# A change to a kernel

A Trainium2 kernel in raw Bass. Each change is traced through the code before it is run; then its result is given, and at the end why.

## The inputs

From the reference program:

~~~python
D_MODEL = 1024
BATCH = 1
SEQ = 256
DEPTH = 2
N_EVEN = (DEPTH + 1) // 2
N_ODD = DEPTH // 2
SB_HEADS = 8
SB_HEAD_DIM = 64
SB_WIDTH = SB_HEADS * SB_HEAD_DIM
Q_BLOCK = 128
CONV_WIDTH = D_MODEL // 2
CONV_KERNEL = 31
EVEN_IN = 3 * SB_WIDTH + 2 * CONV_WIDTH
EVEN_MIX = SB_WIDTH + CONV_WIDTH
POOL_WINDOWS = (2, 4, 8, 16)
POOL_GROUP = D_MODEL // len(POOL_WINDOWS)
N_EXPERTS = 64
TOP_K = 8
N_GROUPS = 8
TOPK_GROUPS = 4
EXPERT_FF = 256
SHARED_FF = 256
ROUTED_SCALE = 2.5
MOE_BLOCK = 256
EPS = 1e-6
kernel_name = "hybrid_sb_conformer_pool_moe_adaln"
_drawn_inputs = setup_inputs
def setup_inputs(seed: int = 0) -> dict:
    key = jax.random.key(seed)
    ks = jax.random.split(key, 26)
    f32 = jnp.float32
    D = D_MODEL
    nrm = lambda k, shape, fan: jax.random.normal(k, shape, f32) * (fan ** -0.5)
    rnd = lambda k, shape, s: s * jax.random.normal(k, shape, f32)
    return {
        "x": jax.random.normal(ks[0], (BATCH, SEQ, D), f32),
        "c": jax.random.normal(ks[1], (BATCH, D), f32),
        "ada_w": rnd(ks[2], (DEPTH, D, 6 * D), 0.01),
        "ada_b": rnd(ks[3], (DEPTH, 6 * D), 0.02),
        "norm1_g": 1.0 + rnd(ks[4], (DEPTH, D), 0.05),
        "norm2_g": 1.0 + rnd(ks[5], (DEPTH, D), 0.05),
        "ev_w_in": nrm(ks[6], (N_EVEN, D, EVEN_IN), D),
        "ev_dw_w": nrm(ks[7], (N_EVEN, CONV_KERNEL, 1, CONV_WIDTH), CONV_KERNEL),
        "ev_dw_b": rnd(ks[8], (N_EVEN, CONV_WIDTH), 0.02),
        "ev_ln_g": 1.0 + rnd(ks[9], (N_EVEN, CONV_WIDTH), 0.05),
        "ev_ln_b": rnd(ks[10], (N_EVEN, CONV_WIDTH), 0.02),
        "ev_w_out": nrm(ks[11], (N_EVEN, EVEN_MIX, D), EVEN_MIX),
        "od_w_in": nrm(ks[12], (N_ODD, D, D), D),
        "od_w_grp": nrm(ks[13], (N_ODD, len(POOL_WINDOWS), POOL_GROUP, POOL_GROUP), POOL_GROUP),
        "od_scale": 1.0 + rnd(ks[14], (N_ODD, D), 0.1),
        "od_w_out": nrm(ks[15], (N_ODD, D, D), D),
        "moe_w_router": nrm(ks[16], (DEPTH, D, N_EXPERTS), D),
        "moe_bias": rnd(ks[17], (DEPTH, N_EXPERTS), 0.01),
        "moe_w1": nrm(ks[18], (DEPTH, N_EXPERTS, D, EXPERT_FF), D),
        "moe_w3": nrm(ks[19], (DEPTH, N_EXPERTS, D, EXPERT_FF), D),
        "moe_w2": nrm(ks[20], (DEPTH, N_EXPERTS, EXPERT_FF, D), EXPERT_FF),
        "sh_w1": nrm(ks[21], (DEPTH, D, SHARED_FF), D),
        "sh_w3": nrm(ks[22], (DEPTH, D, SHARED_FF), D),
        "sh_w2": nrm(ks[23], (DEPTH, SHARED_FF, D), SHARED_FF),
        "final_g": 1.0 + rnd(ks[24], (D,), 0.05),
    }
def setup_inputs(seed=0):
    import zlib
    import numpy as np
    out = dict(_drawn_inputs(seed))
    spreads = {}
    factors = {'norm1_g': 2.785, 'ev_dw_b': 5.718, 'ev_ln_g': 4.267, 'ev_ln_b': 19.397}
    for name, (base, spread) in spreads.items():
        noise = np.random.default_rng([zlib.crc32(name.encode()), seed]).standard_normal(out[name].shape)
        drawn = base * np.exp(spread * noise) if base else spread * noise
        out[name] = __import__('jax').numpy.asarray(drawn.astype(out[name].dtype))
    for name, factor in factors.items():
        out[name] = (out[name] * factor).astype(out[name].dtype)
    return out
~~~

## The kernel

This version passes the check below. Parts that the changes do not touch are left out, as marked.

~~~python
from contextlib import ExitStack
import concourse.bass as bass
from concourse import mybir
F32 = mybir.dt.float32
F32R = mybir.dt.float32r
I32 = mybir.dt.int32
ALU = mybir.AluOpType
ACT = mybir.ActivationFunctionType
AX_X = mybir.AxisListType.X
P = 128
D = 1024
T = 256
TC = T // P
KD = D // P
HEADS, DH = 8, 64
SBW = HEADS * DH
CW = D // 2
TAPS = 31
PADC = TAPS - 1
MC = CW // P
WINDOWS = (2, 4, 8, 16)
PADP = 16
E = 64
GROUPS, PER = 8, 8
TOPG = 4
FF = 256
ROUTED_SCALE = 2.5
EPS = 1e-6
BIG = 1e30
BLK = 64
NBLK = T // BLK
PAIRS = E // 2
ADA = 6 * D
UNIT = 2048
NSLOT = 12
UC = UNIT // KD
ADAC = ADA // PAIRS
HB = 256
TW = P + 4
LOG0 = 23
LIST = 64
GW = 2 * P
V_C, V_G1, V_G2, V_OS, V_DW, V_DB, V_LG, V_LB, V_N = 0, 8, 24, 40, 48, 172, 176, 180, 184
class Chain:
    def __init__(self, eng, sem):
        self.eng, self.sem, self.n = eng, sem, 0
    def step(self, ins):
        ins.then_inc(self.sem, 1)
        self.n += 1
        return self.n
    def wait(self, upto=None):
        self.eng.wait_ge(self.sem, self.n if upto is None else upto)
def trunk(nc, x_d, vec_d, ada_w, ada_b, ev_w_in, ev_w_out, od_w_in, od_w_grp, od_w_out,
          w_router, moe_bias, w1, w3, w2, s1, s3, s2, final_g, out_d):
    with ExitStack() as ctx:
        def sb(name, shape, dt=F32, where=ctx):
            return where.enter_context(nc.sbuf_tensor(name, shape, dt))
        def sem(name):
            return ctx.enter_context(nc.semaphore(name))
        PS = ctx.enter_context(nc.psum_tensor("PS", [P, 8, 512], F32))
        ring = sb("ring", [P, NSLOT, UNIT])
# ... lines 62 to 70 left out
        scl = sb("scl", [P, 2, KD])
        shf = sb("shf", [P, 2, KD])
# ... lines 73 to 76 left out
        before = sb("before", [P, P])
        ones = sb("ones", [P, P])
        slotno = sb("slotno", [P, E])
        idcol = sb("idcol", [P, 2, 4])
# ... lines 81 to 97 left out
        up = sb("up", [P, KD, PADP + T], where=mixer)
# ... lines 99 to 103 left out
        xh = sb("xh", [P, TC, KD, P], F32R)
        xl = sb("xl", [P, TC, KD, P], F32R)
# ... lines 106 to 109 left out
        xg = [xn[:].rearrange("p b (k s) -> p (b k) s", s=GW), xg1[:]]
        hot = sb("hot", [P, 2, TC, GW], F32R)
        idw = sb("idw", [P, 2, TC, TW], F32R)
        hotT = sb("hotT", [P, TC, TW], F32R)
        wslot = sb("wslot", [P, 1])
        hid = sb("hid", [P, FF])
        hidT = sb("hidT", [P, 2, P])
        yh = sb("yh", [P, D], F32R)
        yl = sb("yl", [P, D], F32R)
# ... lines 119 to 125 left out
        wsp = sb("wsp", [P, TC, 2, E], F32R)
# ... lines 127 to 134 left out
        where = sb("where", [P, TC, 1 + NBLK * E])
        need = sb("need", [P, 8])
        rank = sb("rank", [P, 4])
        pick = sb("pick", [P, 3, LIST])
        ctlf = sb("ctlf", [P, 2 * LIST + 1])
        ctl = sb("ctl", [P, 2 * LIST + 1], I32)
# ... lines 141 to 204 left out
        list_filled = sem("list_filled")
# ... lines 206 to 226 left out
                self.slotw_ready = sem(f"{tag}_slotw_ready")
                self.scattered = sem(f"{tag}_scattered")
        main = [Flow(f"main{l}") for l in range(2)]
        more = [Flow(f"more{l}") for l in range(2)]
        more_up_free = [sem(f"more{l}_up_free") for l in range(2)]
        more_down_free = [sem(f"more{l}_down_free") for l in range(2)]
        more_landed = [[sem(f"more{l}_landed{s}") for s in range(3)] for l in range(2)]
        PIECES = ([("gate", m) for m in range(4)] + [("val", m) for m in range(4)]
                  + [("v", i) for i in range(4)] + [("k", m) for m in range(4)] + [("q", m) for m in range(4)])
        NACT_EVEN = 16
        ADA_FOLDS = [0, 2, 4, 6] + list(range(8, 16))
        ADA_ROWS = [1, 3, 5, 7] + list(range(16, 24))
# ... lines 239 to 246 left out
        occupant = [None] * NSLOT
# ... lines 248 to 262 left out
        for l, units in enumerate((even_units, odd_units)):
# ... lines 264 to 274 left out
            rows.append(before_experts)
            for s in range(NSLOT):
                uses[s] += PAIRS // 2
                occupant[s] = "more" if s < 3 else (main[l].down_filled, PAIRS - 1 if s < 6 else PAIRS)
        def unit_source(unit):
            kind, l, i = unit
            if kind == "ada":
                return ada_w[l].rearrange("(p k) n -> p k n", k=KD)[:, :, i * UC:(i + 1) * UC]
            if kind == "in":
                w = ev_w_in if l == 0 else od_w_in
                return w.rearrange("(p k) n -> p k n", k=KD)[:, :, i * UC:(i + 1) * UC]
            if kind == "out":
                w = ev_w_out if l == 0 else od_w_out
                return w.rearrange("(i r p) n -> i p r n", r=2, p=P)[i]
            if kind == "grp":
                return od_w_grp.rearrange("g (r p) n -> p (g r) n", p=P)
            return (s1, s3, s2)[i][l].rearrange("(p k) n -> p (k n)", p=P)
        def slot_view(s, rows):
            return ring[:, s, :].rearrange("p (k n) -> p k n", k=rows)
        def piece_bank(i):
            return PS[:, (0, 1, 5, 6)[i % 4], 0:T]
        block = ctx.enter_context(nc.Block())
        @block.sync
        def _(sp):
            sp.dma_start(x[:], x_d.rearrange("(c p) d -> p c d", p=P)).then_inc(x_landed, 16)
            last_trips = []
            def wait_occupant(who):
                if who == "more":
                    sp.wait_ge(more[0].down_filled, last_trips[0])
                elif who is not None:
                    sp.wait_ge(*who)
            PAIR_ORDER = ((0, 0), (0, 1), (1, 0), (1, 1), (0, 2), (1, 2))
            def load_pair(l, par, it=None, prev=None):
                f = main[l]
                for hf, i in PAIR_ORDER:
                    s = 6 * par + 3 * hf + i
                    if it is None:
                        wait_occupant(prev[s])
                        e = 2 * par + hf
                    else:
                        e = it * 4 + (2 * par + hf)
                        sp.wait_ge(f.up_filled if i < 2 else f.down_filled, it * 2 + (par - 1))
                    sp.dma_start(ring[:, s, :],
                                 (w1, w3, w2)[i][l, bass.ds(e, 1)].rearrange("o (p k) n -> p (o k n)", p=P)
                                 ).then_inc(landed[s], 16)
            def load_ada_next(pair, par, first):
                if not first:
                    sp.wait_ge(adab_used, pair - 1)
                sp.dma_start(adab[par].rearrange("p (k n) -> p k n", k=KD),
                             ada_w[1].rearrange("(p k) n -> p k n", k=KD)[:, :, bass.ds(pair * ADAC, ADAC)]
                             ).then_inc(adab_landed[par], 16)
            for l in range(2):
# ... lines 327 to 350 left out
                        load_pair(l, par, it)
                        if l == 0:
                            load_ada_next(it * 2 + par, par, False)
                f = main[l]
                sp.wait_ge(ctl_ready, l + 1)
                trips = sp.value_load(ctl[0:1, 0:1], min_val=1, max_val=LIST)
                last_trips.append(trips)
                with sp.Fori(0, trips) as i:
                    e = sp.value_load(ctl[0:1, bass.ds(i + (1 + LIST), 1)], min_val=0, max_val=E - 1)
                    for n, w in enumerate((w1, w3, w2)):
                        if n != 1:
                            sp.wait_ge((more_up_free if n == 0 else more_down_free)[l], i + 1)
                        sp.dma_start(ring[:, n, :], w[l, bass.ds(e, 1)].rearrange("o (p k) n -> p (o k n)", p=P)
                                     ).then_inc(more_landed[l][n], 16)
            sp.wait_ge(stored, 16 * TC)
        @block.gpsimd
        def _(pool):
            made = [0]
            def const(ins):
                ins.then_inc(pool_const, 1)
                made[0] += 1
                pool.wait_ge(pool_const, made[0])
            def put(dst, cmp, base, pattern, mult, fill=0.0):
                const(nc.gpsimd.affine_select(out=dst, in_=dst, compare_op=cmp, fill=fill, base=base,
                                              pattern=pattern, channel_multiplier=mult))
# ... lines 376 to 411 left out
        def _(act):
            SMALL = 4
# ... lines 414 to 421 left out
            def square_sums(n):
                if n == 0:
                    act.wait_ge(x_landed, 16)
                for c in range(TC):
                    ins = nc.scalar.activation(xn[:, c, :], x[:, c, :], ACT.Square, scale=float(D) ** -0.5,
                                               accum_out=stat[:, c:c + 1])
                    own.step(ins)
                own.wait()
                nc.scalar.activation(stat[:, 2:4], stat[:, 0:2], ACT.Sqrt, bias=eps[:, 0:1]).then_inc(rms_ready, 1)
            def modulate(n):
                if n == 0:
                    act.wait_ge(params_ready, 1)
                else:
                    act.wait_ge(params_ready, n + 1)
                for k in range(KD):
                    act.wait_ge(xT_filled, KD * n + 2 * (k // 2) + 2)
                    nc.scalar.activation(hT[:, k, :], PS[:, k // 2, (k % 2) * HB:(k % 2) * HB + HB], ACT.Identity,
                                         scale=scl[:, n % 2, k:k + 1], bias=shf[:, n % 2, k:k + 1]
                                         ).then_inc(hT_ready, 1)
            def copy_gates(l):
                for g in range(2):
                    act.wait_ge(gate_filled, 2 * l + g + 1)
                    nc.scalar.copy(gates[:, g, :].rearrange("p (b n) -> p b n", b=2), PS[:, 5:7, :]
                                   ).then_inc(gate_ready, 1)
# ... lines 446 to 490 left out
            def gather_out(f, filled, gp, part):
                act.wait_ge(f.gather_filled, filled)
                for k in range(2 * part, 2 * part + 2):
                    ins = nc.scalar.activation(xg[gp][:, k, :], PS[:, 7, (k % 2) * GW:(k % 2 + 1) * GW],
                                               ACT.Identity, scale=scl[:, 1, k:k + 1], bias=shf[:, 1, k:k + 1])
                ins.then_inc(f.gather_taken, 1)
            def silu(f, pr, rows=P):
                act.wait_ge(f.up_filled, pr + (f.base + 1))
                nc.scalar.activation(hid[0:rows, :], PS[0:rows, 6, 0:FF], ACT.Silu).then_inc(f.silu_ready, 1)
            def turn_out(f, pr):
                act.wait_ge(f.turn_filled, pr + (f.base + 1))
                nc.scalar.copy(hotT[:], PS[:, 7, :].rearrange("p (c n) -> p c n", c=TC)[:, :, 0:TW]
                               ).then_inc(f.turn_taken, 1)
            def y_high(f, pr, rows=P):
                act.wait_ge(f.down_filled, pr + (f.base + 1))
                act.wait_ge(f.slotw_ready, pr + (f.base + 1))
                nc.scalar.activation(yh[0:rows, :].rearrange("p (b n) -> p b n", b=2), PS[0:rows, 4:6, :], ACT.Copy,
                                     scale=wslot[0:rows, 0:1]).then_inc(f.y_high, 1)
            def moe(l):
                square_sums(2 * l + 1)
                modulate(2 * l + 1)
                act.wait_ge(logits_filled, l + 1)
                nc.scalar.activation(sc[:], PS[:, 6, 0:TC * E].rearrange("p (c e) -> p c e", c=TC), ACT.Sigmoid
                                     ).then_inc(scores_ready, 1)
                act.wait_ge(shared_filled, l + 1)
                nc.scalar.activation(shs, PS[:, 4, :], ACT.Silu).then_inc(shared_silu, 1)
                f = main[l]
                for part in range(4):
                    gather_out(f, part + 1, 0, part)
                def pair(pr, n, more_to_come=True):
                    silu(f, pr)
                    if more_to_come:
                        for h in range(2):
                            gather_out(f, pr * 2 + (5 + h), 1 - n // 2, 2 * (n % 2) + h)
                    turn_out(f, pr)
                    y_high(f, pr)
                with act.Fori(0, PAIRS // 4 - 1) as it:
                    for n in range(4):
                        pair(it * 4 + n, n)
                for n in range(4):
                    pair(PAIRS - 4 + n, n, n < 2)
                g = more[l]
                act.wait_ge(ctl_ready, l + 1)
                trips = act.value_load(ctl[0:1, 0:1], min_val=1, max_val=LIST)
                with act.Fori(0, trips) as i:
                    act.wait_ge(g.gather_filled, i + 1)
                    for k in range(KD):
                        ins = nc.scalar.activation(xg[0][:, k, 0:BLK], PS[:, 7, k * BLK:(k + 1) * BLK], ACT.Identity,
                                                   scale=scl[:, 1, k:k + 1], bias=shf[:, 1, k:k + 1])
                    ins.then_inc(g.gather_taken, 1)
                    silu(g, i, BLK)
                    turn_out(g, i)
                    y_high(g, i, BLK)
            copy_gates(0)
            act.wait_ge(xn_ready, 2)
            moe(0)
# ... lines 547 to 567 left out
        def _(dve):
            own = Chain(dve, dve_step)
            V = nc.vector
# ... lines 571 to 616 left out
            def residual(l, which):
                dve.wait_ge(gate_ready, 2 * l + which + 1)
                for c in range(TC):
                    for h in range(2):
                        b = 2 * c + h
                        if which == 0:
                            dve.wait_ge(out_filled, 4 * l + b + 1)
                        cols = slice(h * 512, (h + 1) * 512)
                        own.step(V.tensor_tensor(xn[:, c, cols], PS[:, b, :], gates[:, which, cols], ALU.mult))
                for c in range(TC):
                    for h in range(2):
                        cols = slice(h * 512, (h + 1) * 512)
                        own.wait(own.n if (c, h) == (1, 1) else own.n - 3 + 2 * c + h)
                        ins = V.tensor_tensor(x[:, c, cols], x[:, c, cols], xn[:, c, cols], ALU.add)
                ins.then_inc(xn_ready, 1)
# ... lines 632 to 700 left out
            def block_list(l):
# ... lines 702 to 718 left out
                    ins = V.tensor_scalar(pick[0:E, b, :], slotno[0:E, :], rank[0:E, b:b + 1], None, ALU.is_equal)
                ins.then_inc(pick_ready, 1)
                dve.wait_ge(list_filled, l + 1)
                own.step(V.tensor_reduce(ctlf[0:1, 0:1], PS[0:1, 4, 256:259], AX_X, ALU.add))
                own.wait()
                own.step(V.tensor_scalar(ctl[0:1, 0:1], ctlf[0:1, 0:1], 1.0, None, ALU.max))
                V.tensor_copy(ctl[0:1, 1:1 + 2 * LIST], PS[0:1, 4, 8:8 + 2 * LIST]).then_inc(ctl_ready, 1)
            def one_hot(pr, n):
                for c in range(TC):
                    for hf in range(2):
                        o = (n % 2) * P + hf * BLK
                        ins = V.tensor_scalar(hot[:, n // 2, c, o:o + BLK], slotno[:],
                                              where[:, c, bass.ds(pr * 2 + (1 + hf), 1)], None, ALU.is_equal)
                return ins
# ... lines 733 to 735 left out
                                        wsp[:, c, :, bass.ds(pr * 2, 2)].bitcast(F32))
                return ins
            def one_hot_more(f, i):
                code = dve.value_load(ctl[0:1, bass.ds(i + 1, 1)], min_val=0, max_val=NBLK * E)
                e = dve.value_load(ctl[0:1, bass.ds(i + (1 + LIST), 1)], min_val=0, max_val=E - 1)
                for c in range(TC):
                    V.tensor_scalar(hot[:, 0, c, 0:BLK], slotno[:], where[:, c, bass.ds(code, 1)], None, ALU.is_equal)
                for c in range(TC):
                    ins = V.tensor_copy(idw[:, 0, c, P:TW].rearrange("p (s e) -> p s e", s=2)[:, :, 0:1],
                                        wsp[:, c, :, bass.ds(e, 1)].bitcast(F32))
                ins.then_inc(f.hot_ready, 1)
            def hidden(f, pr, rows=P):
                dve.wait_ge(f.silu_ready, pr + (f.base + 1))
                V.tensor_tensor(hid[0:rows, :], PS[0:rows, 6, FF:2 * FF], hid[0:rows, :], ALU.mult
                                ).then_inc(f.hidden_ready, 1)
                dve.wait_ge(f.hidT_filled, pr + (f.base + 1))
                V.tensor_copy(hidT[:, :, 0:rows], PS[:, 6, 0:2 * P].rearrange("p (m s) -> p m s", m=2)[:, :, 0:rows]
                              ).then_inc(f.hidT_taken, 1)
            def slot_weights(f, pr, halves=2):
                dve.wait_ge(f.turn_taken, pr + (f.base + 1))
                for hf in range(halves):
                    rows = slice(hf * BLK, (hf + 1) * BLK)
                    parts = hotT[rows, :, P + hf:TW:2].bitcast(F32)
                    ins = V.tensor_reduce(wslot[rows, :], parts, mybir.AxisListType.XY, ALU.add)
                ins.then_inc(f.slotw_ready, 1)
            def y_low(f, pr, rows=P):
                dve.wait_ge(f.y_high, pr + (f.base + 1))
                V.scalar_tensor_tensor(out=yl[0:rows, :].rearrange("p (b n) -> p b n", b=2), in0=PS[0:rows, 4:6, :],
                                       scalar=wslot[0:rows, 0:1],
                                       in1=yh[0:rows, :].bitcast(F32).rearrange("p (b n) -> p b n", b=2),
                                       op0=ALU.mult, op1=ALU.subtract).then_inc(f.y_split, 1)
            def fold_ada_next(pr, par):
                dve.wait_ge(adab_landed[par], (pr - par) * 8 + 16)
                wv = adab[par].rearrange("p (k n) -> p k n", k=KD)
                cols = acc[:, bass.ds(pr * ADAC, ADAC)]
                for k in range(KD):
                    if k:
                        dve.wait_ge(ada_step, pr * (KD - 1) + k)
                    ins = V.scalar_tensor_tensor(out=cols if k == KD - 1 else adat[:], in0=wv[:, k, :],
                                                 scalar=cond[:, k:k + 1], in1=cols if k == 0 else adat[:],
                                                 op0=ALU.mult, op1=ALU.add)
                    ins.then_inc(ada_step if k < KD - 1 else adab_used, 1)
            def moe(l):
                f = main[l]
                scale_x(2 * l + 1)
                route(l)
                for n in range(2):
                    slot_weight_columns(n, n)
                    one_hot(n, n).then_inc(f.hot_ready, 1)
                dve.wait_ge(shared_silu, l + 1)
                V.tensor_tensor(shid.rearrange("p m t -> p (m t)"), PS[:, 5, :], shs, ALU.mult
                                ).then_inc(shared_hidden, 1)
                for n in range(2, 4):
                    one_hot(n, n).then_inc(f.hot_ready, 1)
                block_list(l)
                def pair(pr, n, pairs_left=4):
                    hidden(f, pr)
                    if l == 0:
                        fold_ada_next(pr, n % 2)
                    slot_weights(f, pr)
                    if pairs_left > 1:
                        dve.wait_ge(f.turn_filled, pr + 1)
                        ins = slot_weight_columns(pr + 2, n % 2)
                        if pairs_left > 3:
                            ins = one_hot(pr + 4, n)
                        ins.then_inc(f.hot_ready, 1)
                    y_low(f, pr)
                if l == 0:
                    dve.wait_ge(bias_landed[1], 16)
                with dve.Fori(0, PAIRS // 4 - 1) as it:
                    for n in range(4):
                        pair(it * 4 + n, n)
                for n in range(4):
                    pair(PAIRS - 4 + n, n, 3 - n)
                g = more[l]
                trips = dve.value_load(ctl[0:1, 0:1], min_val=1, max_val=LIST)
                dve.wait_ge(f.turn_filled, PAIRS + f.base)
                own.step(V.memset(hot[:, 0, :, BLK:P].bitcast(F32), 0.0))
                own.wait()
                with dve.Fori(0, trips) as i:
                    one_hot_more(g, i)
                    hidden(g, i, BLK)
                    slot_weights(g, i, 1)
                    y_low(g, i, BLK)
                dve.wait_ge(g.scattered, trips)
                residual(l, 1)
            dve.wait_ge(cond_ready, 1)
            dve.wait_ge(bias_landed[0], 16)
# ... lines 824 to 934 left out
        def _(pe):
            M = nc.tensor.matmul
            def transposes(n):
                pe.wait_ge(xn_ready, 2 * n + 1)
                if n == 0:
                    pe.wait_ge(consts, 1)
                for k in range(KD):
                    for c in range(TC):
                        o = (k % 2) * HB + c * P
                        ins = nc.tensor.transpose(PS[:, k // 2, o:o + P], xn[:, c, k::KD], ident[:])
                    ins.then_inc(xT_filled, 1)
# ... lines 946 to 960 left out
            def landed_wait(unit):
                s, n = at[unit]
                pe.wait_ge(landed[s], n)
                return s
# ... lines 965 to 994 left out
            def gather(f, gp, part):
                for k in range(2 * part, 2 * part + 2):
                    o, n = (k % 2) * GW, 0
                    for c in range(TC):
                        for half in (xh, xl):
                            ins = M(PS[:, 7, o:o + GW], half[:, c, k, :], hot[:, gp, c, :],
                                    start=(n == 0), stop=(n == 3))
                            n += 1
                ins.then_inc(f.gather_filled, 1)
            def up(f, gp, first_slot, experts, freed=()):
                for slots in experts:
                    for _, sm, val in slots[0:2]:
                        pe.wait_ge(sm, val)
                for k in range(KD):
                    for hf, slots in enumerate(experts):
                        rows = slice(hf * BLK, (hf + 1) * BLK)
                        tokens = slice(first_slot + hf * BLK, first_slot + (hf + 1) * BLK)
                        s = slots[0][0]
                        w13 = ring[:, s:s + 2, :].rearrange("p j (k n) -> p j k n", k=KD)
                        ins = M(PS[rows, 6, :], xg[gp][:, k, tokens], w13[:, :, k, :], start=(k == 0), stop=(k == KD - 1))
                        if k == 0 and hf < len(freed):
                            ins.then_inc(freed[hf], 1)
                ins.then_inc(f.up_filled, 1)
            def turn_hidden(f, hidden_at):
                pe.wait_ge(f.hidden_ready, hidden_at)
                for m in range(2):
                    ins = nc.tensor.transpose(PS[:, 6, m * P:(m + 1) * P], hid[:, m::2], ident[:])
                ins.then_inc(f.hidT_filled, 1)
            def turn(f, n, gather_at, freed=None):
                pe.wait_ge(f.gather_taken, gather_at)
                o = (n % 2) * P
                for c in range(TC):
                    ins = M(PS[:, 7, c * HB:c * HB + TW], hot[:, n // 2, c, o:o + P], idw[:, n % 2, c, :],
                            start=True, stop=True)
                    if freed is not None and c == 0:
                        ins.then_inc(freed, 1)
                ins.then_inc(f.turn_filled, 1)
            def down(f, experts, hidden_at):
                pe.wait_ge(f.hidT_taken, hidden_at)
                for slots in experts:
                    pe.wait_ge(slots[2][1], slots[2][2])
                for h in range(2):
                    for j in range(2):
                        for hf, slots in enumerate(experts):
                            rows = slice(hf * BLK, (hf + 1) * BLK)
                            ins = M(PS[rows, 4 + h, :], hidT[:, j, rows],
                                    slot_view(slots[2][0], 2)[:, j, h * 512:(h + 1) * 512],
                                    start=(j == 0), stop=(j == 1))
                ins.then_inc(f.down_filled, 1)
            def scatter(f, split_at, rows=P, freed=None):
                pe.wait_ge(f.y_split, split_at)
                for c in range(TC):
                    for h in range(2):
                        for part in (yh, yl):
                            ins = M(PS[:, 2 * c + h, :], hotT[0:rows, c, 0:P], part[0:rows, h * 512:(h + 1) * 512],
                                    start=False, stop=False, skip_group_check=True)
                            if freed is not None:
                                ins.then_inc(freed, 1)
                                freed = None
                ins.then_inc(f.scattered, 1)
            def moe(l):
                n = 2 * l + 1
                transposes(n)
# ... lines 1058 to 1089 left out
                B = f.base
# ... lines 1091 to 1107 left out
                M(PS[0:E, 4, 0:3], before[0:E, 0:E], need[0:E, 0:3], start=True, stop=False)
                M(PS[0:E, 4, 0:3], ones[0:E, 0:E], need[0:E, 3:6], start=False, stop=True).then_inc(rank_filled, 1)
                pe.wait_ge(pick_ready, l + 1)
                for t in range(2):
                    for b in range(3):
                        M(PS[0:1, 4, 8 + t * LIST:8 + (t + 1) * LIST], idcol[0:E, 1 - t, b:b + 1], pick[0:E, b, :],
                          start=(b == 0), stop=(b == 2))
                M(PS[0:1, 4, 256:259], ones[0:E, 0:1], need[0:E, 0:3], start=True, stop=True).then_inc(list_filled, 1)
                def pair(pr, n, gathers=True, first=False, last=False):
                    par, gp = n % 2, n // 2
                    def slot(hf, i):
                        s = 6 * par + 3 * hf + i
                        return s, landed[s], (pr - par) * 8 + (16 * expert_uses[l][s] + 16)
                    experts = [[slot(hf, i) for i in range(3)] for hf in range(2)]
                    if par == 0:
                        pe.wait_ge(f.gather_taken, pr * 2 + 4)
                    up(f, gp, par * P, experts, (more_up_free[l], more_down_free[l]) if last else ())
                    if not first:
                        pe.wait_ge(f.turn_taken, pr)
                    if gathers:
                        if par == 0:
                            pe.wait_ge(f.hot_ready, pr + 4)
                        gather(f, 1 - gp, 2 * par)
                    if not first:
                        scatter(f, pr)
                    turn_hidden(f, pr + 1)
                    if gathers:
                        pe.wait_ge(f.gather_taken, pr * 2 + 5)
                        gather(f, 1 - gp, 2 * par + 1)
                    if first:
                        pe.wait_ge(ctl_ready, l + 1)
                    down(f, experts, pr + 1)
                    if not gathers:
                        pe.wait_ge(f.hot_ready, pr + 3)
                    turn(f, n, pr * 2 + 6 if gathers else 2 * PAIRS)
                for n in range(4):
                    pair(n, n, first=n == 0)
                with pe.Fori(1, PAIRS // 4 - 1) as it:
                    for n in range(4):
                        pair(it * 4 + n, n)
                for n in range(4):
                    pair(PAIRS - 4 + n, n, gathers=n < 2, last=n == 3)
                scatter(f, B + PAIRS)
                g = more[l]
                trips = pe.value_load(ctl[0:1, 0:1], min_val=1, max_val=LIST)
                pe.wait_ge(f.turn_taken, B + PAIRS)
                with pe.Fori(0, trips) as i:
                    def slot(n):
                        return n, more_landed[l][n], i * 16 + 16
                    pe.wait_ge(g.hot_ready, i + 1)
                    for k in range(KD):
                        n = 0
                        for c in range(TC):
                            for part in (xh, xl):
                                ins = M(PS[:, 7, k * BLK:(k + 1) * BLK], part[:, c, k, :], hot[:, 0, c, 0:BLK],
                                        start=(n == 0), stop=(n == 3))
                                n += 1
                    ins.then_inc(g.gather_filled, 1)
                    pe.wait_ge(g.gather_taken, i + 1)
                    experts = [[slot(n) for n in range(3)]]
                    up(g, 0, 0, experts)
                    turn(g, 0, i + 1, more_up_free[l])
                    turn_hidden(g, i + 1)
                    down(g, experts, i + 1)
                    scatter(g, i + 1, BLK, more_down_free[l])
            def ada_rows(units, bank):
                for h, i in enumerate(units):
                    s = landed_wait(("ada", 0, i))
                    wv = slot_view(s, KD)
                    for k in range(KD):
                        ins = M(PS[0:1, bank, h * HB:h * HB + UC], cond[:, k:k + 1], wv[:, k, :],
                                start=(k == 0), stop=(k == KD - 1))
                    ins.then_inc(ada_row_filled, 1)
# ... lines 1181 to 1249 left out
            def even_ready(kk):
                if kk >= 4:
                    pe.wait_ge(conv_mix, kk - 3)
# ... lines 1253 to 1257 left out
            def odd_taken(i):
                pe.wait_ge(proj_taken, NACT_EVEN + i + 1)
# ... lines 1260 to 1278 left out
_NAMES = ["x", "vec", "ada_w", "ada_b", "ev_w_in", "ev_w_out", "od_w_in", "od_w_grp", "od_w_out",
          "moe_w_router", "moe_bias", "moe_w1", "moe_w3", "moe_w2", "sh_w1", "sh_w3", "sh_w2", "final_g"]
def kernel(**inputs):
# ... lines 1282 to 1298 left out
    for name in _NAMES:
        arrays[f"in_{name}"] = np.ascontiguousarray(a[name])
        args.append(nc.dram_tensor(f"in_{name}", a[name].shape, mybir.dt.from_np(a[name].dtype),
                                   kind="ExternalInput").ap())
    args.append(nc.dram_tensor("out", (T, D), F32, kind="ExternalOutput").ap())
# ... lines 1304 to 1307 left out
~~~

## The check

Each version is built for the chip and then run in the instruction-level simulator with its race detector on. The run must end, and the outputs must be finite and agree with the reference within bounds. A version can fail by a data race, a semaphore race, a deadlock, NaN or inf, wrong values, a read of memory that it has not written, or a refusal by the build. The simulator fills memory that was never written with NaN and refuses most reads of bytes that still belong to an earlier tile.

## Change 1, to the kernel above

~~~diff
--- before.py
+++ after.py
@@ -227,10 +227,9 @@
                 self.slotw_ready = sem(f"{tag}_slotw_ready")
                 self.scattered = sem(f"{tag}_scattered")
         main = [Flow(f"main{l}") for l in range(2)]
-        more = [Flow(f"more{l}") for l in range(2)]
         more_up_free = [sem(f"more{l}_up_free") for l in range(2)]
         more_down_free = [sem(f"more{l}_down_free") for l in range(2)]
-        more_landed = [[sem(f"more{l}_landed{s}") for s in range(3)] for l in range(2)]
+        more_landed = [[sem(f"more{l}_landed{s}") for s in range(6)] for l in range(2)]
         PIECES = ([("gate", m) for m in range(4)] + [("val", m) for m in range(4)]
                   + [("v", i) for i in range(4)] + [("k", m) for m in range(4)] + [("q", m) for m in range(4)])
         NACT_EVEN = 16
@@ -275,7 +274,7 @@
             rows.append(before_experts)
             for s in range(NSLOT):
                 uses[s] += PAIRS // 2
-                occupant[s] = "more" if s < 3 else (main[l].down_filled, PAIRS - 1 if s < 6 else PAIRS)
+                occupant[s] = "more" if s < 6 else (main[l].down_filled, PAIRS)
         def unit_source(unit):
             kind, l, i = unit
             if kind == "ada":
@@ -300,7 +299,7 @@
             last_trips = []
             def wait_occupant(who):
                 if who == "more":
-                    sp.wait_ge(more[0].down_filled, last_trips[0])
+                    sp.wait_ge(main[0].down_filled, last_trips[0] + PAIRS)
                 elif who is not None:
                     sp.wait_ge(*who)
             PAIR_ORDER = ((0, 0), (0, 1), (1, 0), (1, 1), (0, 2), (1, 2))
@@ -351,17 +350,18 @@
                         load_pair(l, par, it)
                         if l == 0:
                             load_ada_next(it * 2 + par, par, False)
-                f = main[l]
                 sp.wait_ge(ctl_ready, l + 1)
-                trips = sp.value_load(ctl[0:1, 0:1], min_val=1, max_val=LIST)
+                trips = sp.value_load(ctl[0:1, 0:1], min_val=1, max_val=LIST // 4)
                 last_trips.append(trips)
                 with sp.Fori(0, trips) as i:
-                    e = sp.value_load(ctl[0:1, bass.ds(i + (1 + LIST), 1)], min_val=0, max_val=E - 1)
-                    for n, w in enumerate((w1, w3, w2)):
-                        if n != 1:
-                            sp.wait_ge((more_up_free if n == 0 else more_down_free)[l], i + 1)
-                        sp.dma_start(ring[:, n, :], w[l, bass.ds(e, 1)].rearrange("o (p k) n -> p (o k n)", p=P)
-                                     ).then_inc(more_landed[l][n], 16)
+                    both = [sp.value_load(ctl[0:1, bass.ds(i * 2 + (1 + LIST + hf), 1)], min_val=0, max_val=E - 1)
+                            for hf in range(2)]
+                    for hf, n in PAIR_ORDER:
+                        s = 3 * hf + n
+                        sp.wait_ge((more_down_free if n == 2 else more_up_free)[l], i + 1)
+                        sp.dma_start(ring[:, s, :],
+                                     (w1, w3, w2)[n][l, bass.ds(both[hf], 1)].rearrange("o (p k) n -> p (o k n)", p=P)
+                                     ).then_inc(more_landed[l][s], 16)
             sp.wait_ge(stored, 16 * TC)
         @block.gpsimd
         def _(pool):
@@ -494,18 +494,24 @@
                     ins = nc.scalar.activation(xg[gp][:, k, :], PS[:, 7, (k % 2) * GW:(k % 2 + 1) * GW],
                                                ACT.Identity, scale=scl[:, 1, k:k + 1], bias=shf[:, 1, k:k + 1])
                 ins.then_inc(f.gather_taken, 1)
-            def silu(f, pr, rows=P):
+            def more_gather_out(f, filled, j):
+                act.wait_ge(f.gather_filled, filled)
+                for k in range(4 * j, 4 * j + 4):
+                    ins = nc.scalar.activation(xg[0][:, k, 0:P], PS[:, 7, (k % 4) * P:(k % 4 + 1) * P],
+                                               ACT.Identity, scale=scl[:, 1, k:k + 1], bias=shf[:, 1, k:k + 1])
+                ins.then_inc(f.gather_taken, 1)
+            def silu(f, pr):
                 act.wait_ge(f.up_filled, pr + (f.base + 1))
-                nc.scalar.activation(hid[0:rows, :], PS[0:rows, 6, 0:FF], ACT.Silu).then_inc(f.silu_ready, 1)
+                nc.scalar.activation(hid[:], PS[:, 6, 0:FF], ACT.Silu).then_inc(f.silu_ready, 1)
             def turn_out(f, pr):
                 act.wait_ge(f.turn_filled, pr + (f.base + 1))
                 nc.scalar.copy(hotT[:], PS[:, 7, :].rearrange("p (c n) -> p c n", c=TC)[:, :, 0:TW]
                                ).then_inc(f.turn_taken, 1)
-            def y_high(f, pr, rows=P):
+            def y_high(f, pr):
                 act.wait_ge(f.down_filled, pr + (f.base + 1))
                 act.wait_ge(f.slotw_ready, pr + (f.base + 1))
-                nc.scalar.activation(yh[0:rows, :].rearrange("p (b n) -> p b n", b=2), PS[0:rows, 4:6, :], ACT.Copy,
-                                     scale=wslot[0:rows, 0:1]).then_inc(f.y_high, 1)
+                nc.scalar.activation(yh[:].rearrange("p (b n) -> p b n", b=2), PS[:, 4:6, :], ACT.Copy,
+                                     scale=wslot[:, 0:1]).then_inc(f.y_high, 1)
             def moe(l):
                 square_sums(2 * l + 1)
                 modulate(2 * l + 1)
@@ -517,30 +523,28 @@
                 f = main[l]
                 for part in range(4):
                     gather_out(f, part + 1, 0, part)
-                def pair(pr, n, more_to_come=True):
+                def pair(pr, n, to_come=4):
                     silu(f, pr)
-                    if more_to_come:
-                        for h in range(2):
+                    for h in range(2):
+                        if to_come > 2:
                             gather_out(f, pr * 2 + (5 + h), 1 - n // 2, 2 * (n % 2) + h)
+                        elif to_come == 1:
+                            more_gather_out(f, 2 * PAIRS + 1 + h, h)
                     turn_out(f, pr)
                     y_high(f, pr)
                 with act.Fori(0, PAIRS // 4 - 1) as it:
                     for n in range(4):
                         pair(it * 4 + n, n)
                 for n in range(4):
-                    pair(PAIRS - 4 + n, n, n < 2)
-                g = more[l]
+                    pair(PAIRS - 4 + n, n, 4 - n)
                 act.wait_ge(ctl_ready, l + 1)
-                trips = act.value_load(ctl[0:1, 0:1], min_val=1, max_val=LIST)
+                trips = act.value_load(ctl[0:1, 0:1], min_val=1, max_val=LIST // 4)
                 with act.Fori(0, trips) as i:
-                    act.wait_ge(g.gather_filled, i + 1)
-                    for k in range(KD):
-                        ins = nc.scalar.activation(xg[0][:, k, 0:BLK], PS[:, 7, k * BLK:(k + 1) * BLK], ACT.Identity,
-                                                   scale=scl[:, 1, k:k + 1], bias=shf[:, 1, k:k + 1])
-                    ins.then_inc(g.gather_taken, 1)
-                    silu(g, i, BLK)
-                    turn_out(g, i)
-                    y_high(g, i, BLK)
+                    silu(f, i + PAIRS)
+                    turn_out(f, i + PAIRS)
+                    y_high(f, i + PAIRS)
+                    for j in range(2):
+                        more_gather_out(f, i * 2 + (2 * PAIRS + 3 + j), j)
             copy_gates(0)
             act.wait_ge(xn_ready, 2)
             moe(0)
@@ -719,7 +723,9 @@
                     ins = V.tensor_scalar(pick[0:E, b, :], slotno[0:E, :], rank[0:E, b:b + 1], None, ALU.is_equal)
                 ins.then_inc(pick_ready, 1)
                 dve.wait_ge(list_filled, l + 1)
-                own.step(V.tensor_reduce(ctlf[0:1, 0:1], PS[0:1, 4, 256:259], AX_X, ALU.add))
+                own.step(V.tensor_scalar(ctlf[0:1, 1:1 + LIST // 2], PS[0:1, 4, 8:8 + LIST:2], 0.5, None, ALU.is_gt))
+                own.wait()
+                own.step(V.tensor_reduce(ctlf[0:1, 0:1], ctlf[0:1, 1:1 + LIST // 2], AX_X, ALU.add))
                 own.wait()
                 own.step(V.tensor_scalar(ctl[0:1, 0:1], ctlf[0:1, 0:1], 1.0, None, ALU.max))
                 V.tensor_copy(ctl[0:1, 1:1 + 2 * LIST], PS[0:1, 4, 8:8 + 2 * LIST]).then_inc(ctl_ready, 1)
@@ -736,33 +742,32 @@
                                         wsp[:, c, :, bass.ds(pr * 2, 2)].bitcast(F32))
                 return ins
             def one_hot_more(f, i):
-                code = dve.value_load(ctl[0:1, bass.ds(i + 1, 1)], min_val=0, max_val=NBLK * E)
-                e = dve.value_load(ctl[0:1, bass.ds(i + (1 + LIST), 1)], min_val=0, max_val=E - 1)
-                for c in range(TC):
-                    V.tensor_scalar(hot[:, 0, c, 0:BLK], slotno[:], where[:, c, bass.ds(code, 1)], None, ALU.is_equal)
-                for c in range(TC):
-                    ins = V.tensor_copy(idw[:, 0, c, P:TW].rearrange("p (s e) -> p s e", s=2)[:, :, 0:1],
-                                        wsp[:, c, :, bass.ds(e, 1)].bitcast(F32))
+                for hf in range(2):
+                    code = dve.value_load(ctl[0:1, bass.ds(i * 2 + (1 + hf), 1)], min_val=0, max_val=NBLK * E)
+                    e = dve.value_load(ctl[0:1, bass.ds(i * 2 + (1 + LIST + hf), 1)], min_val=0, max_val=E - 1)
+                    for c in range(TC):
+                        V.tensor_scalar(hot[:, 0, c, hf * BLK:(hf + 1) * BLK], slotno[:],
+                                        where[:, c, bass.ds(code, 1)], None, ALU.is_equal)
+                    for c in range(TC):
+                        ins = V.tensor_copy(idw[:, 0, c, P:TW].rearrange("p (s e) -> p s e", s=2)[:, :, hf:hf + 1],
+                                            wsp[:, c, :, bass.ds(e, 1)].bitcast(F32))
                 ins.then_inc(f.hot_ready, 1)
-            def hidden(f, pr, rows=P):
+            def hidden(f, pr):
                 dve.wait_ge(f.silu_ready, pr + (f.base + 1))
-                V.tensor_tensor(hid[0:rows, :], PS[0:rows, 6, FF:2 * FF], hid[0:rows, :], ALU.mult
-                                ).then_inc(f.hidden_ready, 1)
+                V.tensor_tensor(hid[:], PS[:, 6, FF:2 * FF], hid[:], ALU.mult).then_inc(f.hidden_ready, 1)
                 dve.wait_ge(f.hidT_filled, pr + (f.base + 1))
-                V.tensor_copy(hidT[:, :, 0:rows], PS[:, 6, 0:2 * P].rearrange("p (m s) -> p m s", m=2)[:, :, 0:rows]
-                              ).then_inc(f.hidT_taken, 1)
-            def slot_weights(f, pr, halves=2):
+                V.tensor_copy(hidT[:], PS[:, 6, 0:2 * P].rearrange("p (m s) -> p m s", m=2)).then_inc(f.hidT_taken, 1)
+            def slot_weights(f, pr):
                 dve.wait_ge(f.turn_taken, pr + (f.base + 1))
-                for hf in range(halves):
+                for hf in range(2):
                     rows = slice(hf * BLK, (hf + 1) * BLK)
                     parts = hotT[rows, :, P + hf:TW:2].bitcast(F32)
                     ins = V.tensor_reduce(wslot[rows, :], parts, mybir.AxisListType.XY, ALU.add)
                 ins.then_inc(f.slotw_ready, 1)
-            def y_low(f, pr, rows=P):
+            def y_low(f, pr):
                 dve.wait_ge(f.y_high, pr + (f.base + 1))
-                V.scalar_tensor_tensor(out=yl[0:rows, :].rearrange("p (b n) -> p b n", b=2), in0=PS[0:rows, 4:6, :],
-                                       scalar=wslot[0:rows, 0:1],
-                                       in1=yh[0:rows, :].bitcast(F32).rearrange("p (b n) -> p b n", b=2),
+                V.scalar_tensor_tensor(out=yl[:].rearrange("p (b n) -> p b n", b=2), in0=PS[:, 4:6, :],
+                                       scalar=wslot[:, 0:1], in1=yh[:].bitcast(F32).rearrange("p (b n) -> p b n", b=2),
                                        op0=ALU.mult, op1=ALU.subtract).then_inc(f.y_split, 1)
             def fold_ada_next(pr, par):
                 dve.wait_ge(adab_landed[par], (pr - par) * 8 + 16)
@@ -799,6 +804,9 @@
                         if pairs_left > 3:
                             ins = one_hot(pr + 4, n)
                         ins.then_inc(f.hot_ready, 1)
+                    elif pairs_left == 1:
+                        dve.wait_ge(f.turn_filled, pr + 1)
+                        one_hot_more(f, 0)
                     y_low(f, pr)
                 if l == 0:
                     dve.wait_ge(bias_landed[1], 16)
@@ -807,17 +815,14 @@
                         pair(it * 4 + n, n)
                 for n in range(4):
                     pair(PAIRS - 4 + n, n, 3 - n)
-                g = more[l]
-                trips = dve.value_load(ctl[0:1, 0:1], min_val=1, max_val=LIST)
-                dve.wait_ge(f.turn_filled, PAIRS + f.base)
-                own.step(V.memset(hot[:, 0, :, BLK:P].bitcast(F32), 0.0))
-                own.wait()
+                trips = dve.value_load(ctl[0:1, 0:1], min_val=1, max_val=LIST // 4)
                 with dve.Fori(0, trips) as i:
-                    one_hot_more(g, i)
-                    hidden(g, i, BLK)
-                    slot_weights(g, i, 1)
-                    y_low(g, i, BLK)
-                dve.wait_ge(g.scattered, trips)
+                    hidden(f, i + PAIRS)
+                    slot_weights(f, i + PAIRS)
+                    dve.wait_ge(f.turn_filled, i + (PAIRS + 1))
+                    one_hot_more(f, i + 1)
+                    y_low(f, i + PAIRS)
+                dve.wait_ge(f.scattered, trips + PAIRS)
                 residual(l, 1)
             dve.wait_ge(cond_ready, 1)
             dve.wait_ge(bias_landed[0], 16)
@@ -1041,17 +1046,26 @@
                                     slot_view(slots[2][0], 2)[:, j, h * 512:(h + 1) * 512],
                                     start=(j == 0), stop=(j == 1))
                 ins.then_inc(f.down_filled, 1)
-            def scatter(f, split_at, rows=P, freed=None):
+            def scatter(f, split_at):
                 pe.wait_ge(f.y_split, split_at)
                 for c in range(TC):
                     for h in range(2):
                         for part in (yh, yl):
-                            ins = M(PS[:, 2 * c + h, :], hotT[0:rows, c, 0:P], part[0:rows, h * 512:(h + 1) * 512],
+                            ins = M(PS[:, 2 * c + h, :], hotT[:, c, 0:P], part[:, h * 512:(h + 1) * 512],
                                     start=False, stop=False, skip_group_check=True)
+                ins.then_inc(f.scattered, 1)
+            def more_gather(f, j, freed=None):
+                for k in range(4 * j, 4 * j + 4):
+                    o, n = (k % 4) * P, 0
+                    for c in range(TC):
+                        for part in (xh, xl):
+                            ins = M(PS[:, 7, o:o + P], part[:, c, k, :], hot[:, 0, c, 0:P],
+                                    start=(n == 0), stop=(n == 3))
                             if freed is not None:
                                 ins.then_inc(freed, 1)
                                 freed = None
-                ins.then_inc(f.scattered, 1)
+                            n += 1
+                ins.then_inc(f.gather_filled, 1)
             def moe(l):
                 n = 2 * l + 1
                 transposes(n)
@@ -1110,9 +1124,9 @@
                 pe.wait_ge(pick_ready, l + 1)
                 for t in range(2):
                     for b in range(3):
-                        M(PS[0:1, 4, 8 + t * LIST:8 + (t + 1) * LIST], idcol[0:E, 1 - t, b:b + 1], pick[0:E, b, :],
-                          start=(b == 0), stop=(b == 2))
-                M(PS[0:1, 4, 256:259], ones[0:E, 0:1], need[0:E, 0:3], start=True, stop=True).then_inc(list_filled, 1)
+                        ins = M(PS[0:1, 4, 8 + t * LIST:8 + (t + 1) * LIST], idcol[0:E, 1 - t, b:b + 1], pick[0:E, b, :],
+                                start=(b == 0), stop=(b == 2))
+                ins.then_inc(list_filled, 1)
                 def pair(pr, n, gathers=True, first=False, last=False):
                     par, gp = n % 2, n // 2
                     def slot(hf, i):
@@ -1128,18 +1142,24 @@
                         if par == 0:
                             pe.wait_ge(f.hot_ready, pr + 4)
                         gather(f, 1 - gp, 2 * par)
+                    if last:
+                        pe.wait_ge(f.hot_ready, PAIRS + 3)
+                        more_gather(f, 0)
                     if not first:
                         scatter(f, pr)
                     turn_hidden(f, pr + 1)
                     if gathers:
                         pe.wait_ge(f.gather_taken, pr * 2 + 5)
                         gather(f, 1 - gp, 2 * par + 1)
+                    if last:
+                        pe.wait_ge(f.gather_taken, 2 * PAIRS + 1)
+                        more_gather(f, 1)
                     if first:
                         pe.wait_ge(ctl_ready, l + 1)
                     down(f, experts, pr + 1)
                     if not gathers:
                         pe.wait_ge(f.hot_ready, pr + 3)
-                    turn(f, n, pr * 2 + 6 if gathers else 2 * PAIRS)
+                    turn(f, n, 2 * PAIRS + 2 if last else pr * 2 + 6 if gathers else 2 * PAIRS)
                 for n in range(4):
                     pair(n, n, first=n == 0)
                 with pe.Fori(1, PAIRS // 4 - 1) as it:
@@ -1147,29 +1167,22 @@
                         pair(it * 4 + n, n)
                 for n in range(4):
                     pair(PAIRS - 4 + n, n, gathers=n < 2, last=n == 3)
-                scatter(f, B + PAIRS)
-                g = more[l]
-                trips = pe.value_load(ctl[0:1, 0:1], min_val=1, max_val=LIST)
-                pe.wait_ge(f.turn_taken, B + PAIRS)
+                trips = pe.value_load(ctl[0:1, 0:1], min_val=1, max_val=LIST // 4)
                 with pe.Fori(0, trips) as i:
-                    def slot(n):
-                        return n, more_landed[l][n], i * 16 + 16
-                    pe.wait_ge(g.hot_ready, i + 1)
-                    for k in range(KD):
-                        n = 0
-                        for c in range(TC):
-                            for part in (xh, xl):
-                                ins = M(PS[:, 7, k * BLK:(k + 1) * BLK], part[:, c, k, :], hot[:, 0, c, 0:BLK],
-                                        start=(n == 0), stop=(n == 3))
-                                n += 1
-                    ins.then_inc(g.gather_filled, 1)
-                    pe.wait_ge(g.gather_taken, i + 1)
-                    experts = [[slot(n) for n in range(3)]]
-                    up(g, 0, 0, experts)
-                    turn(g, 0, i + 1, more_up_free[l])
-                    turn_hidden(g, i + 1)
-                    down(g, experts, i + 1)
-                    scatter(g, i + 1, BLK, more_down_free[l])
+                    experts = [[(3 * hf + n, more_landed[l][3 * hf + n], i * 16 + 16) for n in range(3)]
+                               for hf in range(2)]
+                    pe.wait_ge(f.gather_taken, i * 2 + (2 * PAIRS + 2))
+                    up(f, 0, 0, experts)
+                    scatter(f, i + PAIRS)
+                    turn(f, 0, i * 2 + (2 * PAIRS + 2), more_up_free[l])
+                    turn_hidden(f, i + (PAIRS + 1))
+                    down(f, experts, i + (PAIRS + 1))
+                    pe.wait_ge(f.hot_ready, i + (PAIRS + 2))
+                    pe.wait_ge(f.turn_taken, i + (PAIRS + 1))
+                    more_gather(f, 0, more_down_free[l])
+                    pe.wait_ge(f.gather_taken, i * 2 + (2 * PAIRS + 3))
+                    more_gather(f, 1)
+                scatter(f, trips + PAIRS)
             def ada_rows(units, bank):
                 for h, i in enumerate(units):
                     s = landed_wait(("ada", 0, i))
~~~

### Trace

**Step 1. Hunks in order.**
- Setup: `more` flows removed; `more_landed` grows to 6 semaphores per layer; slots 0–5 become occupant `"more"`.
- SP: `wait_occupant` uses `main[0].down_filled`; the extra loop loads two experts per trip into slots 0–5, with `max_val=LIST // 4`.
- ACT: `more_gather_out` reads bank 7 and writes `xg[0][:, k, 0:P]`; `rows` is dropped; the last pair drains two gathers; each trip ends with two drains.
- DVE: trips are counted from even list entries; `one_hot_more` fills both halves; `one_hot_more(f, 0)` is in a tail pair and `one_hot_more(f, i + 1)` in the loop; the memset is gone; the loop uses `f`.
- PE: `more_gather`; the last pair gathers for trip 0; the `[256:259]` matmul is removed; the loop is reordered, with a final `scatter(f, trips + PAIRS)`.

**Step 2. Trip count and list bounds.** Can more than 16 trips be needed? There are 256·8 = 2048 assignments. An expert needs at least 65 for one extra block, 129 for two, 193 for three, so at most 31 extras exist and 16 trips suffice. `PS[0:1, 4, 8:8 + LIST:2]` has 32 elements, matching `ctlf[0:1, 1:33]`. The reduce follows `own.wait()`. `list_filled` now rides on the last list matmul, and MATMULs complete in order. The prefetch at i = 15 reads `ctl` at 33, 34 and 97, 98, inside 129. An empty entry gives code 0, which the old minimum of one trip could also use. The body of `block_list` is partly unseen, but the printed lines fit.

**Step 3. Weight slots.** Pair 31 uses slots 6–11. Its first two `up` matmuls increment `more_up_free` and `more_down_free`, after pair 30's `down` on slots 0–5. SP waits for 1 at i = 0. Trip 0 raises up-free to 2 in `turn`, after `up`, and down-free to 2 at the first `more_gather` matmul, after `down`. SP waits for 2 at i = 1. PE waits on landed values 16, 32, and so on. The in-order completion of matmuls closes this handoff. The layer 1 reload waits for `last_trips[0] + PAIRS` downs, which is all of them.

**Step 4. Gather counts and bank 7.** Initially `gather_filled` reaches 4, and pairs 0–29 add 60, giving 64. The last pair makes 65 and 66; ACT with `to_come == 1` at n = 3 waits for exactly these. PE waits for taken 65 before the second half and 66 before `turn`. `turn_taken` 31 precedes the first half. Trip 0 waits for taken 66, then at its end drains 67 and 68; trip 1 waits for 68. Bank 7 handoff agrees between trips. The halves occupy 4·128 = 512 columns.

**Step 5. First one-hot of the extras.** `pairs_left` is `3 - n`, so the `== 1` branch is n = 2, pr = 30. It waits for `turn_filled` 31, so turn(30), the last reader of `idw[:, 0]`, has ended, and turn(29), the last reader of `hot[:, 0]`, too. Both 64-column halves and all four `idw` tail columns are overwritten, which answers the removed memset. Increments of `hot_ready`: four at the start, 28 from pairs 0–27, two from pairs 28 and 29, giving 34; this branch makes 35. PE's `PAIRS + 3` is 35. Trip 0's one-hot is safe.

**Step 6. Next one-hots inside the loop.** Which value marks `one_hot_more(f, i + 1)`? Trip 0 makes the 36th increment, trip 1 the 37th, trip 15 the 51st: `i + PAIRS + 4`. PE waits
`pe.wait_ge(f.hot_ready, i + (PAIRS + 2))`,
which is 34 at i = 0, 35 at i = 1, 49 at i = 15. At i = 0 PE had already passed 35 in pair 31. The wait therefore orders nothing about the wanted one-hot.

Does another wait cover it? Before the gather PE also waits for `hidT_taken` 33 (in `down`) and `turn_taken` 33. DVE increments `hidT_taken` in `hidden`, ahead of `slot_weights` and `one_hot_more`. `turn_taken` comes from ACT after `turn_filled`. The second half waits for `gather_taken` 67, which ACT issues after `y_high`, which needs `slotw_ready`, again before `one_hot_more`. `y_split` is after the one-hot, but PE waits for 33 only in the following `scatter`. None covers it.

So DVE writes `hot[:, 0, c, ...]` while `more_gather` may read it, with nothing ordering the two. Trips are at least 1, so this pair of accesses always exists. The overview page of the Trainium skill states that engines run in parallel and only semaphores order them. This is a data race on `hot`.

**Step 7. Opposite direction and `idw`.** `one_hot_more(f, i + 1)` waits for `turn_filled` i + 33, so trip i's `turn` and the gathers issued before it are done. For `turn` of trip i + 1, `scatter` first waits for `y_split` i + 33, which follows the one-hot on DVE. The `idw` read is covered; only the gather's read of `hot` is open.

**Step 8. End of the loop and `xn`.** `xg[0]` is a view of `xn`. The last trip still prefetches, and ACT's final `more_gather_out` writes `xg[0][:, 4:8, 0:P]`, that is parts of `xn[:, 1, :]`. DVE waits for `f.scattered`, `trips + PAIRS`, then `residual` writes `xn`. PE's final `scatter` follows `more_gather(f, 1)` but waits only for `y_split`, which depends on `y_high`, earlier on ACT than the drain. `gate_ready` for layer 0 does not help either: `copy_gates(0)` is issued before `moe(0)`. Nothing orders that last ACT write against DVE's `V.tensor_tensor(xn[:, c, cols], ...)`. A second unordered pair of writes exists, later in the run.

**Step 9. Remaining handoffs.** `down` of trip i reuses banks 4 and 5 after `scatter` waited for `y_split` i + 32. `up` reuses bank 6 after the previous `hidT_taken`. `turn_out` overwrites `hotT` only after `turn`, which PE issues after the previous `scatter`. `wslot` is rewritten after `y_low`, which waits for `y_high`. No cycle of waits appears: SP's frees come ahead of the loads they release, and DVE's 35th increment needs only turn(30). Full-row operands in `hid`, `yh`, `yl` are filled by both halves.

**Step 10. Weighing.** The counts for slots, gathers and trips hold, and no deadlock is visible. The `hot_ready` target is two too low, met in layer 0's first extra trip, and the unwaited final drain into `xn` follows. Both are unordered accesses on every run. The forecast is that the race detector reports a data race, first on `hot`.

Verdict before the run: it fails with a data race (chance of passing: 4 in 100).

### Result

The version failed with a data race.

~~~text
RaceCondition: Single-core race (core 0)
WRITE(hot) without proper synchronization with prior op READ(hot) which is PE instruction #2219, but this WRITE is only synchronized with PE instructions through #2205.
Prior Instruction I-4922 :  PE Matmult out=[dt.float32@PS_set+3712:[[4096, 128], [1, 128]]] in=[dt.float32r@hot_set:[[1024, 128], [1, 128]], dt.float32r@xl_set+128:[[2048, 128], [1, 128]]] start_tensor_calc=False stop_tensor_calc=False tile_size=(128, 128) tile_position=(0, 0) 
Current Instruction I-2510 : DVE TensorScalarPtr out=[dt.float32r@hot_set:[[1024, 128], [1, 64]]] in=[dt.float32@slotno_set:[[64, 128], [1, 64]], dt.float32@where_set:R[DVE_tmp_2513][[514, 128], [1, 1]]] op0=AluOpType.is_equal reverse0=False op1=AluOpType.bypass reverse1=False apply_transpose=False is_tensor_scalar_addr=False is_scalar_tensor_tensor=False is_tensor_tensor_scan=False negate_second_output=False 
~~~

## Trying a fix

Step 6 found it: READ #2219 is trip 0's `more_gather(f, 0)`, WRITE I-2510 is `one_hot_more(f, 1)`, synchronized only through #2205, trip 0's last hidden transpose. The wait needs `PAIRS + 4`. Step 8's unwaited drain into `xn` needs the final `gather_taken`.

~~~diff
--- before.py
+++ after.py
@@ -1178,9 +1178,10 @@
                     turn_hidden(f, i + (PAIRS + 1))
                     down(f, experts, i + (PAIRS + 1))
-                    pe.wait_ge(f.hot_ready, i + (PAIRS + 2))
+                    pe.wait_ge(f.hot_ready, i + (PAIRS + 4))
                     pe.wait_ge(f.turn_taken, i + (PAIRS + 1))
                     more_gather(f, 0, more_down_free[l])
                     pe.wait_ge(f.gather_taken, i * 2 + (2 * PAIRS + 3))
                     more_gather(f, 1)
+                pe.wait_ge(f.gather_taken, trips * 2 + (2 * PAIRS + 2))
                 scatter(f, trips + PAIRS)
             def ada_rows(units, bank):
~~~

The target 36 at i = 0 is the increment of `one_hot_more(f, 1)`, which needs only the transposes and `turn` that precede PE's wait, so no cycle arises. Drains total 66 plus two per trip, and none needs the final `scatter`; `scattered` then orders them before `residual`. The remaining risk is a fault in left-out lines, such as `f.base` or buffer reuse, that the first race hid. Chance of passing: 87 in 100.

The patched version passed the check.

The patch cures the race on `hot`. The wait ahead of the last `scatter` was not tested alone, so the run does not prove that hunk; the patched version was not run on a chip. It gives up that `scatter`'s overlap with the final drain. "only the transposes and `turn`" is false: `silu_ready` needs `up` too, which also precedes PE's wait, so the conclusion holds. The gap of 14 instructions, eight of `down` and six of the gather, places the read in the `more_gather(f, 0)` of the trip whose transpose is #2205. The message does not name the trip: trip 0 is inferred, because the two accesses are unordered there already.

## Why change 1 failed

Engines run in parallel and only semaphores order them, as the Trainium skill's big-picture page states; a wait protects data only if its target cannot be reached before an increment that is ordered after the write of that data. Before the change, `pe.wait_ge(g.hot_ready, i + 1)` on a separate flow awaited exactly the trip's own one-hot. A chip could be harmed too: where another trip follows, its tokens could be gathered by a stale or half-written selection.

The trace in hindsight. The forecast was right. Step 6 decided it: it set the trip's increment against the awaited value and found that no other wait covers the write. The result settles the doubt about `hot`. Step 8's fault, the last drain into `xn` against `residual`, was reported by no run; by the code it holds. The patched version closes it on PE, where the final `scatter` waits for all 66 + 2·trips drains, so that `scattered` carries the order on to DVE. Step 2's reading of an empty entry rested partly on `block_list`, partly left out. Step 9's "needs only turn(30)" is too narrow: DVE's 35th increment also follows waits for `silu_ready`, `hidT_filled` and `turn_taken` and, in layer 0, for `adab_landed`. On PE it needs nothing later than turn(30), so no cycle follows from it.

To carry over. When a loop is turned into a prefetching one on a shared semaphore, count every increment made before the loop, including the prologue's extra one, and check that no wait's target can be reached before the increment that follows the write it must protect, unless another wait already orders that write; then find who awaits the last, unused prefetch.
